# A change to a kernel

A Trainium2 kernel in Tile for eight cores. Each change is traced through the code before it is run; then its result is given, and at the end why.

## The inputs

From the reference program:

~~~python
D_MODEL = 1024
BATCH = 1
SEQ = 256
DEPTH = 2
HEAD_DIM = 64
MIX_WIDTH = 768
MEM_HEADS = 4
MEM_WIDTH = MEM_HEADS * HEAD_DIM
N_MEM = 256
A_Q_HEADS = MIX_WIDTH // HEAD_DIM
A_KV_HEADS = 4
A_GROUP = A_Q_HEADS // A_KV_HEADS
WINDOW = 128
BLOCK = 128
B_HEADS = MIX_WIDTH // (2 * HEAD_DIM)
B_VDIM = 2 * HEAD_DIM
Q_BLOCK = 128
D_FF = 3584
N_EXPERTS = 8
TOP_K = 2
MOE_BLOCK = 128
EPS = 1e-6
NEG_INF = -1e30
N_EVEN = (DEPTH + 1) // 2
N_ODD = DEPTH // 2
A_QW = A_Q_HEADS * HEAD_DIM
A_KVW = A_KV_HEADS * HEAD_DIM
A_IN = A_QW + 2 * A_KVW + MEM_WIDTH
B_IN = 3 * MIX_WIDTH + MEM_WIDTH
OUT_IN = MIX_WIDTH + MEM_WIDTH
kernel_name = 'hybrid_swa_diffattn_memory_moe_encoder'
_drawn_inputs = setup_float32
def setup_float32(seed: int = 0) -> dict:
    key = jax.random.key(0)
    ks = jax.random.split(key, 20)
    f32 = jnp.float32
    def w(k, shape, fan_in):
        return jax.random.normal(k, shape, f32) * fan_in ** -0.5
    x = jax.random.normal(ks[0], (BATCH, SEQ, D_MODEL), f32)
    mem = jax.random.normal(ks[1], (BATCH, N_MEM, D_MODEL), f32)
    norm_g = 1.0 + 0.05 * jax.random.normal(ks[2], (DEPTH, 4, D_MODEL), f32)
    mem_norm_g = 1.0 + 0.05 * jax.random.normal(ks[3], (D_MODEL,), f32)
    w_mem_kv = w(ks[4], (D_MODEL, 2 * MEM_WIDTH), D_MODEL)
    a_w_in = w(ks[5], (N_EVEN, D_MODEL, A_IN), D_MODEL)
    a_sink = 0.5 * jax.random.normal(ks[6], (N_EVEN, A_Q_HEADS), f32)
    a_w_out = w(ks[7], (N_EVEN, OUT_IN, D_MODEL), OUT_IN)
    b_w_in = w(ks[8], (N_ODD, D_MODEL, B_IN), D_MODEL)
    b_lambda = 0.1 * jax.random.normal(ks[9], (N_ODD, 4, HEAD_DIM), f32)
    b_subln_g = 1.0 + 0.05 * jax.random.normal(ks[10], (N_ODD, B_VDIM), f32)
    b_w_out = w(ks[11], (N_ODD, OUT_IN, D_MODEL), OUT_IN)
    ffn_w_gate = w(ks[12], (N_EVEN, D_MODEL, D_FF), D_MODEL)
    ffn_w_up = w(ks[13], (N_EVEN, D_MODEL, D_FF), D_MODEL)
    ffn_w_down = w(ks[14], (N_EVEN, D_FF, D_MODEL), D_FF)
    moe_w_router = w(ks[15], (N_ODD, D_MODEL, N_EXPERTS), D_MODEL)
    moe_w_gate = w(ks[16], (N_ODD, N_EXPERTS, D_MODEL, D_FF), D_MODEL)
    moe_w_up = w(ks[17], (N_ODD, N_EXPERTS, D_MODEL, D_FF), D_MODEL)
    moe_w_down = w(ks[18], (N_ODD, N_EXPERTS, D_FF, D_MODEL), D_FF)
    return {'x': x, 'mem': mem, 'norm_g': norm_g, 'mem_norm_g': mem_norm_g, 'w_mem_kv': w_mem_kv,
            'a_w_in': a_w_in, 'a_sink': a_sink, 'a_w_out': a_w_out,
            'b_w_in': b_w_in, 'b_lambda': b_lambda, 'b_subln_g': b_subln_g, 'b_w_out': b_w_out,
            'ffn_w_gate': ffn_w_gate, 'ffn_w_up': ffn_w_up, 'ffn_w_down': ffn_w_down,
            'moe_w_router': moe_w_router, 'moe_w_gate': moe_w_gate, 'moe_w_up': moe_w_up, 'moe_w_down': moe_w_down}
def setup_float32(seed=0):
    import zlib
    import numpy as np
    out = dict(_drawn_inputs(seed))
    spreads = {}
    factors = {}
    for name, (base, spread) in spreads.items():
        noise = np.random.default_rng([zlib.crc32(name.encode()), seed]).standard_normal(out[name].shape)
        drawn = base * np.exp(spread * noise) if base else spread * noise
        out[name] = jnp.asarray(drawn.astype(out[name].dtype))
    for name, factor in factors.items():
        out[name] = (out[name] * factor).astype(out[name].dtype)
    return out
def setup_inputs():
    return {k: jnp.asarray(v).astype(jnp.bfloat16) for k, v in setup_float32(0).items()}
~~~

## The kernel

This version passes the check below. Parts that the changes do not touch are left out, as marked.

~~~python
import math
import numpy as np
from concourse import bass, mybir
from concourse import dve_ops
from concourse.masks import make_identity
F32 = mybir.dt.float32
BF = mybir.dt.bfloat16
HF = mybir.dt.float16
ACT = mybir.ActivationFunctionType
ALU = mybir.AluOpType
AX = mybir.AxisListType
ds = bass.ds
G8 = [list(range(8))]
EPS = 1e-6
CORE = ("core_a", "core_b", "hbm")
def input_shard_spec():
    return {
        "ffn_w_gate": (None, None, CORE),
        "ffn_w_up": (None, None, CORE),
        "ffn_w_down": (None, CORE, None),
        "b_w_out": (None, CORE, None),
        "moe_w_gate": (None, None, None, CORE),
        "moe_w_up": (None, None, None, CORE),
        "moe_w_down": (None, None, CORE, None),
    }
# ... lines 26 to 38 left out
    ct = np.zeros((8, 128, 8), np.float32)
# ... lines 40 to 46 left out
def kernel(tc, ins, outs):
    nc = tc.nc
    out = outs[0]
    V, S, P, T, SY = nc.vector, nc.scalar, nc.gpsimd, nc.tensor, nc.sync
# ... lines 51 to 56 left out
    ET = mybir.EngineType
    with ExitStack() as es:
        cst = es.enter_context(tc.sbuf_pool(name="cst", bufs=1))
        sb = es.enter_context(tc.sbuf_pool(name="sb", bufs=1))
        wp = es.enter_context(tc.sbuf_pool(name="wp", bufs=NBUF))
        psp = es.enter_context(tc.psum_pool(name="psp", bufs=1))
        es.enter_context(tc.manual_schedule(engines={ET.PE, ET.SP, ET.Activation, ET.DVE, ET.Pool}))
        def ps(tag, shape, dt=F32):
            return psp.tile(shape, dt, name=f"ps_{tag}", tag=f"bank{tag}")
        def t(shape, dt, name, tag=None, pool=None, bufs=None):
            kw = {}
            if tag:
                kw["tag"] = tag
            if bufs:
                kw["bufs"] = bufs
            return (pool or sb).tile(shape, dt, name=name, **kw)
        def dep(inst, on):
            tc.add_manual_dep(inst.ins, on.ins.name, mybir.DependencyInfo(mybir.DependencyClass.Sync, mybir.DependencyReason.DATA), reason="pace")
        x_v = ins["x"][0].rearrange("(b p) d -> p b d", p=128)
        m_v = ins["mem"][0].rearrange("(b p) d -> p b d", p=128)
        xt = t([128, 2, 1024], BF, "xt", "A")
        mt = t([128, 2, 1024], BF, "mt", "B")
        gst = t([80, 128], BF, "gst", pool=cst)
        SY.dma_start(out=xt[:, 0, :], in_=x_v[:, 0, :])
        S.dma_start(out=gst[0:64, :], in_=ins["norm_g"][:, :, :].rearrange("l n (c p) -> (l n c) p", p=128))
        SY.dma_start(out=xt[:, 1, :], in_=x_v[:, 1, :])
        S.dma_start(out=gst[64:72, :], in_=ins["mem_norm_g"][:].rearrange("(c p) -> c p", p=128))
        S.dma_start(out=gst[72:73, :], in_=ins["b_subln_g"][:, :])
        S.preload_act_table_set("natural_log_exp_and_others")
        pid = nc.partition_id()
        grp = pid // 2
        blk = pid % 2
        aw = ins["a_w_in"][0].rearrange("(c p) f -> p c f", p=128)
        wa = t([128, 8, 384], BF, "wa", "W6")
        wv = t([128, 8, 64], BF, "wv")
        SY.dma_start(out=wa[:, :, 0:192], in_=aw[:, :, ds(grp * 192, 192)])
        SY.dma_start(out=wa[:, :, 256:320], in_=aw[:, :, ds(grp * 64 + 768, 64)])
        SY.dma_start(out=wa[:, :, 192:256], in_=aw[:, :, ds(grp * 64 + 1280, 64)])
        ct = t([128, 8], F32, "ct", pool=cst)
        SY.dma_start(out=ct[:], in_=ct_d[ds(pid, 1), :, :].rearrange("o p f -> (o p) f"))
        d0 = t([128, 256], BF, "d0", pool=cst)
        SY.dma_start(out=d0[:], in_=dist0_d[ds(blk, 1), :, :].rearrange("o p f -> (o p) f"))
        sinkb = t([128, 3], BF, "sinkb", pool=cst)
        SY.dma_start(out=sinkb[:], in_=ins["a_sink"][:, ds(grp * 3, 3)].partition_broadcast(128).rearrange("p o f -> p (o f)"))
        SY.dma_start(out=mt[:, 0, :], in_=m_v[:, 0, :])
        SY.dma_start(out=mt[:, 1, :], in_=m_v[:, 1, :])
        SY.dma_start(out=wv[:], in_=aw[:, :, ds(grp * 64 + 1024, 64)])
        mw = ins["w_mem_kv"].rearrange("(c p) f -> p c f", p=128)
        wmk = t([128, 8, 64], BF, "wmk")
        wmv = t([128, 8, 64], BF, "wmv")
        SY.dma_start(out=wmk[:], in_=mw[:, :, ds(grp * 64, 64)])
        SY.dma_start(out=wmv[:], in_=mw[:, :, ds(grp * 64 + 256, 64)])
        wo = t([128, 2, 1024], BF, "wo", "G")
        SY.dma_start(out=wo[:, 0, :], in_=ins["a_w_out"][0, ds(grp * 192, 128), :])
        SY.dma_start(out=wo[0:64, 1, :], in_=ins["a_w_out"][0, ds(grp * 192 + 128, 64), :])
        SY.dma_start(out=wo[64:128, 1, :], in_=ins["a_w_out"][0, ds(grp * 64 + 768, 64), :])
        d1 = t([128, 2, 256], BF, "d1", pool=cst)
        SY.dma_start(out=d1[:], in_=dist1_d[:, :, :])
        lamb = t([128, 4, 64], BF, "lamb", pool=cst)
        SY.dma_start(out=lamb[:], in_=ins["b_lambda"][0].partition_broadcast(128))
        stream = []
        pads = []
        def zero_pads():
            while pads:
                P.memset(pads.pop()[64:128, 3, :], 0.0)
        def piece(dst, src):
            stream.append((dst, src))
        def feed(n, after=None):
            for _ in range(n):
                if not stream:
                    return
                d, s_ = stream.pop(0)
                i = SY.dma_start(out=d, in_=s_)
                if after is not None:
                    dep(i, after)
                    after = None
        def gu_view(w):
            return w.rearrange("(c p) f -> p c f", p=128)
        def queue_expert(g, u, d, fill=False):
            wt = wp.tile([128, 8, 896], BF, name="wgu", tag="gu")
            wd = wp.tile([128, 4, 1024], BF, name="wdn", tag="wd")
            if fill:
                piece(wd[64:128, 3, :], d[384:448, :])
            else:
                pads.append(wd)
            for o, w in ((0, g), (448, u)):
                for hf in range(2):
                    piece(wt[:, 4 * hf:4 * hf + 4, o:o + 448], gu_view(w)[:, 4 * hf:4 * hf + 4, :])
            piece(wd[0:64, 3, :], d[384:448, :])
            piece(wd[:, 0:2, :], d[0:256, :].rearrange("(k p) d -> p k d", p=128))
            piece(wd[:, 2, :], d[256:384, :])
            return wt, wd
        fw, fwd = queue_expert(ins["ffn_w_gate"][0], ins["ffn_w_up"][0], ins["ffn_w_down"][0])
        feed(7)
        bw = ins["b_w_in"][0].rearrange("(c p) f -> p c f", p=128)
        ismem = pid // 6
        midx = (pid - 6) * ismem
        wm1 = t([128, 8, 256], BF, "wm1", "H0")
        mcol = nc.snap(midx * 128, min_val=0, max_val=128)
        piece(wm1[:, :, 0:128], mw[:, :, ds(mcol, 128)])
        piece(wm1[:, :, 128:256], mw[:, :, ds(mcol + 256, 128)])
        wb = t([128, 8, 384], BF, "wb", "W6")
        hidx = nc.snap(pid * (1 - ismem) * 128, min_val=0, max_val=640)
        piece(wb[:, :, 0:128], bw[:, :, ds(nc.snap(pid * 128 + ismem * 1536, min_val=0, max_val=2432), 128)])
        piece(wb[:, :, 128:256], bw[:, :, ds(hidx + 768, 128)])
        piece(wb[:, :, 256:384], bw[:, :, ds(hidx + 1536, 128)])
        wbo = t([128, 1024], BF, "wbo")
        piece(wbo[:], ins["b_w_out"][0])
        wr = t([128, 8, 8], BF, "wr", pool=cst)
        piece(wr[:], ins["moe_w_router"][0].rearrange("(c p) e -> p c e", p=128))
        gw, uw, dw = ins["moe_w_gate"][0], ins["moe_w_up"][0], ins["moe_w_down"][0]
        experts = [queue_expert(gw[e], uw[e], dw[e]) for e in range(NPRE - 1)]
        ident = t([128, 128], BF, "ident", pool=cst)
        make_identity(nc, ident[:])
        onesf = t([128, 128], F32, "onesf", pool=cst)
        P.memset(onesf[:], 1.0)
        epst = t([128, 1], F32, "epst", pool=cst)
        P.memset(epst[:], EPS)
        identh = t([128, 128], HF, "identh", pool=cst)
        P.tensor_copy(identh[:], ident[:])
        wz = t([128, 512], BF, "wz", pool=cst)
        V.memset(wz[:], 0.0)
        onesb = t([128, 128], BF, "onesb", pool=cst)
        V.memset(onesb[:], 1.0 / 1024)
        ones128 = t([128, 128], BF, "ones128", pool=cst)
        V.memset(ones128[:], 1.0 / 128)
        def warm(n, bank, cols=512):
            if n <= 0:
                return
            w = ps(bank, [128, 512])
            for i in range(n):
                T.matmul(w[:, 0:cols], onesb[:], wz[:, 0:cols], start=True, stop=True)
        warm(W0, 7)
        gps = ps(0, [128, 80], BF)
        T.transpose(gps[:, 0:73], gst[0:73, :], ident[0:73, 0:73])
        gT = t([128, 80], F32, "gT", pool=cst)
        V.tensor_copy(gT[:, 0:73], gps[:, 0:73])
        def gcols(l, n):
            return gT[:, (l * 4 + n) * 8:(l * 4 + n) * 8 + 8]
        scr = t([128, 1024], BF, "scr", "H2")
        ss = t([128, 4], F32, "ss", pool=cst)
        rs = t([128, 4], F32, "rs", pool=cst)
        xgT = t([128, 8, 256], HF, "xgT", "C")
        mgT = t([128, 8, 256], HF, "mgT", "D")
        xres = t([128, 8, 2, 16], F32, "xres")
        def stats(src, i, col):
            S.activation(scr[:], src[:, i, :], ACT.Square, accum_out=ss[:, col:col + 1])
        def trans(src, i, dst, gc, bank, res):
            tp = ps(bank, [128, 8, 128], BF)
            for c in range(8):
                T.transpose(tp[:, c, :], src[:, i, c * 128:(c + 1) * 128], ident[:])
            if gc is None:
                V.tensor_copy(dst[:, :, i * 128:(i + 1) * 128], tp[:])
            else:
                V.tensor_tensor(dst[:, :, i * 128:(i + 1) * 128], tp[:], gc.unsqueeze(2).to_broadcast([128, 8, 128]), ALU.mult)
            if res:
                V.tensor_copy(xres[:, :, i, :], tp[:, :, ds(pid * 16, 16)])
        def rstd(dst, src, scale, n=128):
            S.activation(dst, src, ACT.Ln, bias=epst[0:n, 0:1], scale=scale)
            S.activation(dst, dst, ACT.Exp, scale=-0.5)
        rB = t([128, 2, 256], F32, "rB")
        dg = t([128, 2, 128], F32, "dg", "dgx")
        def rbcast(s_, bank):
            rps = ps(bank, [128, 256])
            for i in range(2):
                V.tensor_scalar(dg[:, i, :], ident[:], rs[:, 2 * s_ + i:2 * s_ + i + 1], None, ALU.mult)
                T.matmul(rps[:, i * 128:(i + 1) * 128], onesf[:], dg[:, i, :], start=True, stop=True)
            V.tensor_copy(rB[:, s_, :], rps[:])
        stats(xt, 0, 0)
        stats(xt, 1, 1)
        trans(xt, 0, xgT, gcols(0, 0), 2, True)
        trans(xt, 1, xgT, gcols(0, 0), 3, True)
        rstd(rs[:, 0:2], ss[:, 0:2], 1.0 / 1024)
        warm(W1, 7)
        qps = ps(6, [128, 2, 128])
        def qproj(j):
            for c in range(8):
                T.matmul(qps[:, j, :], wa[:, c, j * 128:(j + 1) * 128], xgT[:, c, ds(blk * 128, 128)], start=(c == 0), stop=(c == 7))
        qproj(0)
        rbcast(0, 1)
        stats(mt, 0, 2)
        stats(mt, 1, 3)
        V.tensor_copy(wa[:, :, 320:384], wa[:, :, 256:320])
        bias0 = t([128, 4, 256], F32, "bias0", "F")
        P.memset(bias0[:, 3, :], 0.0)
        nsink = t([128, 4], F32, "nsink", pool=cst)
        P.memset(nsink[:], 1.0e30)
        P.tensor_scalar(nsink[:, 0:3], sinkb[:], -1.0, None, ALU.mult)
        for h in range(3):
            P.tensor_scalar(bias0[:, h, :], d0[:], ct[:, h:h + 1], None, ALU.mult)
        st = t([128, 4, 257], F32, "st", "E")
        P.tensor_copy(st[:, :, 256], nsink[:])
        wmks = t([128, 8, 64], HF, "wmks", "km")
        wmvs = t([128, 8, 64], HF, "wmvs")
        gmem = gT[:, 64:72]
        P.tensor_tensor(wmks[:], wmk[:], gmem.unsqueeze(2).to_broadcast([128, 8, 64]), ALU.mult)
        P.tensor_tensor(wmvs[:], wmv[:], gmem.unsqueeze(2).to_broadcast([128, 8, 64]), ALU.mult)
        zero_pads()
        kps = ps(7, [128, 256])
        for c in range(8):
            T.matmul(kps[:], wa[:, c, 256:384], xgT[:, c, :], start=(c == 0), stop=(c == 7))
        qproj(1)
        kT = t([128, 256], HF, "kT", "kk")
        V.tensor_tensor(kT[:], kps[:], rB[:, 0, :], ALU.mult)
        qT = t([128, 2, 128], HF, "qT", "qq")
        rq = rB[:, 0, ds(blk * 128, 128)]
        V.scalar_tensor_tensor(qT[:], qps[:], 0.125, rq.unsqueeze(1).to_broadcast([128, 2, 128]), ALU.mult, ALU.mult)
        trans(mt, 0, mgT, None, 2, False)
        spA = ps(4, [128, 2, 256])
        spB = ps(5, [128, 2, 256])
        T.matmul(spA[:, 0, :], qT[0:64, 0, :], kT[0:64, :], start=True, stop=True)
        T.matmul(spB[:, 0, :], qT[64:128, 0, :], kT[64:128, :], start=True, stop=True)
        T.matmul(spA[:, 1, :], qT[0:64, 1, :], kT[0:64, :], start=True, stop=True)
        heads = [spA[:, 0, :], spB[:, 0, :], spA[:, 1, :], spB[:, 1, :]]
        nmx = t([128, 4], F32, "nmx")
        sm = t([128, 4], F32, "sm")
        rd = t([128, 4], F32, "rd")
        pe = t([128, 4, 258], HF, "pe", "H3")
        dgr = t([128, 4, 128], HF, "dgr", "dgx")
        pT = t([128, 4, 2, 128], HF, "pT", "P2")
        def scores(n, bias, st_, st2, pe_, nm_, sm_, src, init):
            V.custom_op(dve_ops.TENSOR_TENSOR_REDUCE_ADD_MIN, out=st_, in0=src, in1=bias, s0=init, s1=-1.0, accum_out=nm_)
            S.activation(pe_, st2, ACT.Exp, scale=-1.0, bias=nm_, accum_out=sm_)
        def score0(h):
            scores(h, bias0[:, h, :], st[:, h, 0:256], st[:, h, :], pe[:, h, 0:257], nmx[:, h:h + 1], sm[:, h:h + 1], heads[h], nsink[:, h:h + 1])
        rstd(rs[:, 2:4], ss[:, 2:4], 1.0 / 1024)
        score0(0)
        trans(mt, 1, mgT, None, 3, False)
        rbcast(1, 1)
        score0(1)
        score0(2)
        mkps = ps(7, [128, 256])
        for c in range(8):
            T.matmul(mkps[64:128, :], wmks[:, c, :], mgT[:, c, :], start=(c == 0), stop=(c == 7))
        mkT = t([128, 256], HF, "mkT", "mm")
        V.tensor_tensor(mkT[64:128, :], mkps[64:128, :], rB[64:128, 1, :], ALU.mult)
        T.matmul(spB[:, 1, :], qT[64:128, 1, :], mkT[64:128, :], start=True, stop=True)
        score0(3)
        vps = ps(6, [128, 2, 64])
        for i in range(2):
            for c in range(8):
                T.matmul(vps[:, i, :], xgT[:, c, i * 128:(i + 1) * 128], wv[:, c, :], start=(c == 0), stop=(c == 7))
        vt = t([128, 2, 64], HF, "vt")
        for i in range(2):
            S.activation(vt[:, i, :], vps[:, i, :], ACT.Copy, scale=rs[:, i:i + 1])
        def norm_t(hp):
            V.reciprocal(rd[:, 2 * hp:2 * hp + 2], sm[:, 2 * hp:2 * hp + 2])
            for h in (2 * hp, 2 * hp + 1):
                V.tensor_scalar(dgr[:, h, :], identh[:], rd[:, h:h + 1], None, ALU.mult)
            ptp = ps(2 + hp, [128, 2, 2, 128])
            for hh in range(2):
                for kb in range(2):
                    T.matmul(ptp[:, hh, kb, :], pe[:, hp * 2 + hh, kb * 128:(kb + 1) * 128], dgr[:, hp * 2 + hh, :], start=True, stop=True)
            return ptp
        ptp = norm_t(0)
        S.copy(pT[:, 0:2], ptp[:])
        mvps = ps(6, [128, 2, 64])
        for i in range(2):
            for c in range(8):
                T.matmul(mvps[:, i, :], mgT[:, c, i * 128:(i + 1) * 128], wmvs[:, c, :], start=(c == 0), stop=(c == 7))
        mvt = t([128, 2, 64], HF, "mvt")
        for i in range(2):
            S.activation(mvt[:, i, :], mvps[:, i, :], ACT.Copy, scale=rs[:, 2 + i:3 + i])
        ptp = norm_t(1)
        S.copy(pT[:, 2], ptp[:, 0])
        V.tensor_copy(pT[:, 3], ptp[:, 1])
        ops0 = ps(4, [128, 2, 128])
        for h in range(4):
            lo = (h % 2) * 64
            for kb in range(2):
                lhs = vt[:, kb, :] if h < 3 else mvt[:, kb, :]
                T.matmul(ops0[lo:lo + 64, h // 2, :], lhs, pT[:, h, kb, :], start=(kb == 0), stop=(kb == 1))
        mixT = t([128, 2, 128], HF, "mixT", "mx")
        V.tensor_copy(mixT[:], ops0[:])
        osend = t([128, 8, 8, 16], HF, "osend", "K1")
        for half in range(2):
            op = ps(6 + half, [128, 4, 128])
            for cc in range(4):
                c = half * 4 + cc
                for k in range(2):
                    T.matmul(op[:, cc, :], wo[:, k, c * 128:(c + 1) * 128], mixT[:, k, :], start=(k == 0), stop=(k == 1))
            dst = osend[:, :, half * 4:half * 4 + 4, :].rearrange("p s c t -> p c s t")
            src = op[:].rearrange("p c (s t) -> p c s t", s=8)
            fl = (V.tensor_copy if half == 0 else S.copy)(dst, src)
        orecv = t([128, 8, 8, 16], HF, "orecv", "H1")
        def exchange(pairs, **pat):
            with tc.collective(replica_groups=G8, shared_outs=[d for d, _ in pairs], sems=len(pairs)) as cc:
                ns = [cc.remote_dma_broadcast_einops(d, s_, remote_sem=cc.sems[i], **pat) for i, (d, s_) in enumerate(pairs)]
                for i, (d, _) in enumerate(pairs):
                    cc.wait_inc(cc.sems[i], ns[i], acquire=[d])
        def a2a(dst, src):
            exchange([(dst[:, :, 4 * h:4 * h + 4, :].rearrange("p r c n -> p r (c n)"), src[:, :, 4 * h:4 * h + 4, :].rearrange("p r c n -> p r (c n)"))
                      for h in range(2)], rearrange="R p S f -> S p R f")
        def allgather(dst, src):
            exchange([(dst[:, :, 4 * h:4 * h + 4, :].rearrange("p r c n -> p r (c n)"), src[:, 4 * h:4 * h + 4].rearrange("p c b t -> p (c b t)"))
                      for h in range(2)], repeat="R p f -> S p R f")
        a2a(orecv, osend)
        feed(NF1)
        feed(NF2, fl)
        warm(4, 7)
        lscr = t([128, 2, 64], F32, "lscr", pool=cst)
        lsum = t([128, 2], F32, "lsum", pool=cst)
        for i in range(2):
            V.tensor_tensor(lscr[:, i, :], lamb[:, 2 * i, :], lamb[:, 2 * i + 1, :], ALU.mult)
            V.reduce_sum(lsum[:, i:i + 1], lscr[:, i, :], axis=AX.X)
        S.activation(lsum[:], lsum[:], ACT.Exp)
        lam_init = 0.8 - 0.6 * math.exp(-0.3)
        nlam = t([128, 1], F32, "nlam", pool=cst)
        V.tensor_tensor(nlam[:], lsum[:, 1:2], lsum[:, 0:1], ALU.subtract)
        V.tensor_scalar(nlam[:], nlam[:], lam_init, ct[:, 4:5], ALU.subtract, ALU.mult)
        hf = t([128, 1], F32, "hf", pool=cst)
        V.tensor_scalar(hf[:], ct[:, 4:5], -0.5, None, ALU.mult)
        gsub = t([128, 1], F32, "gsub", pool=cst)
        V.tensor_scalar(gsub[:], gT[:, 72:73], 1.0 - lam_init, ct[:, 4:5], ALU.mult, ALU.mult)
        V.tensor_tensor(gsub[:], gsub[:], ct[:, 5:6], ALU.add)
        def rms_stat(src_cbt, nm):
            sq = t([128, 8, 2, 16], BF, f"sq{nm}", "sq", bufs=2)
            S.activation(sq[:], src_cbt, ACT.Square)
            warm(WS, 7)
            mp = ps(1, [128, 32])
            for c in range(8):
                T.matmul(mp[:], onesb[:], sq[:, c, :, :].rearrange("p b t -> p (b t)"), start=(c == 0), stop=(c == 7))
            r = t([128, 32], F32, f"r{nm}", "rr", bufs=2)
            rstd(r[:], mp[:], 1.0)
            return r[:].rearrange("p (b t) -> p b t", b=2).unsqueeze(1).to_broadcast([128, 8, 2, 16])
        def gbc(l, n):
            return gcols(l, n).unsqueeze(2).unsqueeze(3).to_broadcast([128, 8, 2, 16])
        def post_norm(o_cbt, l, n, xin, nm, dt=F32):
            u = t([128, 8, 2, 16], F32, f"u{nm}", "u", bufs=2)
            V.tensor_tensor(u[:], o_cbt, gbc(l, n), ALU.mult)
            r = rms_stat(o_cbt, nm)
            warm(WP, 7)
            V.tensor_tensor(u[:], u[:], r, ALU.mult)
            xo = t([128, 8, 2, 16], dt, f"x{nm}", "xo" if dt == F32 else "h4b", bufs=3 if dt == F32 else 1)
            V.tensor_tensor(xo[:], u[:], xin[:], ALU.add)
            return xo
        def pre_norm(xin, l, n, nm, dt=HF):
            r = rms_stat(xin[:], nm)
            warm(WQ, 7)
            u = t([128, 8, 2, 16], F32, f"u{nm}", "u", bufs=2)
            V.tensor_tensor(u[:], xin[:], gbc(l, n), ALU.mult)
            h = t([128, 8, 2, 16], dt, f"h{nm}", "h", bufs=2)
            return h, V.tensor_tensor(h[:], u[:], r, ALU.mult), u, r
        o1 = ps(0, [128, 8, 2, 16])
        for h in range(2):
            for g in range(4):
                last = T.matmul(o1[:, 4 * h:4 * h + 4].rearrange("p c b t -> p b c t"), identh[:],
                                orecv[:, 2 * g:2 * g + 2, 4 * h:4 * h + 4, :], start=(g == 0), stop=(g == 3))
        x1 = post_norm(o1[:], 0, 1, xres, "1")
        h1, hi, _, _ = pre_norm(x1, 0, 2, "2")
        S.preload_act_table_set("silu_and_others")
        wm1s = t([128, 8, 256], HF, "wm1s", "H3")
        V.tensor_tensor(wm1s[:], wm1[:], gmem.unsqueeze(2).to_broadcast([128, 8, 256]), ALU.mult)
        hT = t([128, 8, 8, 32], HF, "hT", "C")
        allgather(hT, h1)
        feed(NF3, hi)
        warm(WX, 7)
        def sw_mul(hid, sg, pa, k):
            pass
        hid = t([128, 4, 256], HF, "hid", "K1")
        V.memset(hid[64:128, 3, :], 0.0)
        sg = t([128, 4, 256], F32, "sg", "A")
        big = t([128, 8, 8, 32], HF, "fsend", "B")
        fb = [ps(2 + i, [128, 2, 256]) for i in range(4)]
        def blkp(j):
            return fb[j // 2][:, j % 2, :]
        first = None
        for h in range(2):
            for j in (3, 0, 4, 6):
                for c in range(4 * h, 4 * h + 4):
                    mm = T.matmul(blkp(j), fw[:, c, j * 128:(j + 1) * 128], hT[:, :, c, :], start=(c == 0), stop=(c == 7))
                if first is None:
                    first = mm
        for j in (3, 0, 4, 1, 5, 2):
            if j in (1, 5, 2):
                for c in range(8):
                    T.matmul(blkp(j), fw[:, c, j * 128:(j + 1) * 128], hT[:, :, c, :], start=(c == 0), stop=(c == 7))
            if j < 4:
                n = 64 if j == 3 else 128
                S.activation(sg[0:n, j, :], blkp(j)[0:n], ACT.Silu)
                if j == 3:
                    V.tensor_tensor(hid[0:64, 3, :], blkp(6)[64:128], sg[0:64, 3, :], ALU.mult)
                if j == 2:
                    V.tensor_tensor(hid[0:64, 2, :], blkp(5)[64:128], sg[0:64, 2, :], ALU.mult)
                    V.tensor_tensor(hid[64:128, 2, :], blkp(6)[0:64], sg[64:128, 2, :], ALU.mult)
            else:
                k = j - 4
                V.tensor_tensor(hid[0:64, k, :], blkp(3 + k)[64:128], sg[0:64, k, :], ALU.mult)
                V.tensor_tensor(hid[64:128, k, :], blkp(4 + k)[0:64], sg[64:128, k, :], ALU.mult)
        S.preload_act_table_set("natural_log_exp_and_others")
        def down_out(get_lhs, rhs_of_k, ks, send, banks):
            pts = [ps(b, [128, 2, 256]) for b in banks]
            def mms(cp, kl):
                for ci in range(2):
                    for k in kl:
                        T.matmul(pts[cp][:, ci, :], get_lhs(k, cp * 2 + ci), rhs_of_k(k), start=(ci == 0 and k == ks[0]), stop=(ci == 1 and k == ks[-1]))
# ... lines 453 to 455 left out
            for cp in range(4):
                mms(cp, ks[-1:] if cp < 2 else ks)
                dst = send[:, :, cp * 2:cp * 2 + 2, :].rearrange("p s c n -> p c s n")
                src = pts[cp][:].rearrange("p c (s n) -> p c s n", s=8)
                last = (V.tensor_copy if cp % 2 == 0 else S.copy)(dst, src)
            return last
        fl = down_out(lambda k, c: fwd[:, k, c * 128:(c + 1) * 128], lambda k: hid[:, k, :], [3, 0, 1, 2], big, (6, 0, 2, 3))
        frecv = t([128, 8, 8, 32], HF, "frecv", "F")
        a2a(frecv, big)
        experts.append(queue_expert(gw[NPRE - 1], uw[NPRE - 1], dw[NPRE - 1]))
        zero_pads()
        feed(NF4, fl)
        km = t([128, 256], F32, "km", "km")
        vm = t([128, 2, 2, 128], F32, "vm", "H2")
        P.memset(vm[:], 0.0)
        kmp = ps(4, [128, 256])
        for c in range(8):
            T.matmul(kmp[:], wm1s[:, c, 0:128], mgT[:, c, :], start=(c == 0), stop=(c == 7))
        V.scalar_tensor_tensor(km[:], kmp[:], ct[:, 5:6], rB[:, 1, :], ALU.mult, ALU.mult)
        vmp = ps(5, [128, 2, 128])
        for i in range(2):
            for c in range(8):
                T.matmul(vmp[:, i, :], mgT[:, c, i * 128:(i + 1) * 128], wm1s[:, c, 128:256], start=(c == 0), stop=(c == 7))
        for i in range(2):
            for a in range(2):
                V.tensor_scalar(vm[:, a, i, a * 64:a * 64 + 64], vmp[:, i, a * 64:a * 64 + 64], rs[:, 2 + i:3 + i], ct[:, 5:6], ALU.mult, ALU.mult)
        bias1 = t([128, 2, 256], F32, "bias1", pool=cst)
        P.tensor_scalar(bias1[:], d1[:], ct[:, 3:4], None, ALU.mult)
        warm(WX, 7)
        def sum8(recv, tag):
            o = ps(tag, [128, 8, 2, 16])
            for h in range(2):
                for r in range(8):
                    last = T.matmul(o[:, 4 * h:4 * h + 4].rearrange("p c b t -> p (c b t)"), identh[:],
                                    recv[:, r, 4 * h:4 * h + 4, :].rearrange("p c n -> p (c n)"), start=(r == 0), stop=(r == 7))
            return o, last
        f1, last = sum8(frecv, 0)
        x2 = post_norm(f1[:], 0, 3, x1, "3")
# ... lines 494 to 496 left out
        feed(NF5, hi)
        warm(WX, 7)
        q1p = ps(4, [128, 256])
        k1p = ps(5, [128, 256])
        v1t = ps(6, [128, 256])
        for h in range(2):
            for i, o in enumerate((q1p, k1p, v1t)):
                for c in range(4 * h, 4 * h + 4):
                    mm = T.matmul(o[:], wb[:, c, i * 128:(i + 1) * 128], hT1[:, :, c, :], start=(c == 0), stop=(c == 7))
        q1 = t([128, 256], HF, "q1", "qq")
        S.activation(q1[:], q1p[:], ACT.Copy, scale=0.125)
        k1 = t([128, 256], HF, "k1", "kk")
        V.scalar_tensor_tensor(k1[:], k1p[:], ct[:, 4:5], km[:], ALU.mult, ALU.add)
        s1 = [ps(2 + a, [128, 2, 256]) for a in range(2)]
        for qb in range(2):
# ... lines 512 to 533 left out
        def norm1(qb):
            for a in range(2):
                i = qb * 2 + a
                V.reciprocal(rd1[:, i:i + 1], sm1[:, i:i + 1])
                V.tensor_scalar(dgr1[:, i, :], identh[:], rd1[:, i:i + 1], None, ALU.mult)
                for kb in range(2):
                    T.matmul(tps[qb][:, a, kb, :], pe1[:, qb, a, kb * 128:(kb + 1) * 128], dgr1[:, qb * 2 + a, :], start=True, stop=True)
# ... lines 541 to 574 left out
        P.affine_select(out=tri[:, 0, :], in_=tri[:, 0, :], compare_op=ALU.is_gt, fill=0.0, base=0, pattern=[[1, 128]], channel_multiplier=-1)
# ... lines 576 to 608 left out
        tp = ps(3, [32, 8, 128], HF)
# ... lines 610 to 624 left out
        hall = t([128, 2, 1032], HF, "hall", "F")
        def gather_rows(dst, src):
            exchange([(dst[:, b, :], src[b * 16:(b + 1) * 16, :]) for b in range(2)], repeat="R t f -> S (R t) f")
        gather_rows(hall, row)
# ... lines 629 to 633 left out
        def zero_gt():
            gt_ = [ps(i, [128, 4, 128]) for i in range(4)]
            for g in gt_:
                T.matmul(g[:].rearrange("p a b -> p (a b)"), onesb[:], wz[:], start=True, stop=True)
            return gt_
        gt0 = zero_gt()
        M = t([128, 2, 8], F32, "M")
# ... lines 641 to 644 left out
        mm = T.matmul(rk[:, 0, :], tri[:, 0, :], Mb[:, 0, :], start=True, stop=True)
# ... lines 646 to 660 left out
        def overflow():
            over.append(nc.values_load(mxi[0:1, 0:1], min_val=0, max_val=256))
        def moe_pass(off, first):
# ... lines 664 to 668 left out
            def onehots(e):
                for b in range(2):
                    (V if e < 2 else P).tensor_scalar(pm[:, b, e, :], io[:, off:off + 128], rks[:, b, e:e + 1], M[:, b, e:e + 1], ALU.is_equal, ALU.mult)
            def gather(e):
                for hf in range(2):
                    pt = gt[(e % 2) * 2 + hf]
                    for ci in range(4):
                        for b in range(2):
                            c = hf * 4 + ci
                            T.matmul(pt[:, ci, :].shape_from_register(srs[e]), hall[:, b, c * 128:(c + 1) * 128],
                                     pm[:, b, e, :].shape_from_register(srs[e]), start=(b == 0), stop=(b == 1))
                    (V.tensor_copy if hf == 0 else S.copy)(xes[e // 2][:, e % 2, hf * 4:hf * 4 + 4, :], pt[:])
            def ctrans(e):
                pc = ps(7 if e % 2 else 4, [128, 257])
                for b in range(2):
                    T.matmul(pc[:, b * 128:(b + 1) * 128], pm[:, b, e, :], ident[:], start=(b == 0), stop=False)
                for b in range(2):
                    T.matmul(pc[:, 256:257], pm[:, b, e, :], hall[:, b, 1024 + e:1025 + e], start=False, stop=(b == 1))
                V.tensor_copy(gs[:, e:e + 1], pc[:, 256:257])
                S.copy(cT[:, e].rearrange("p b t -> p (b t)"), pc[:, 0:256])
# ... lines 689 to 704 left out
            def down(e, wd):
                ys = t([128, 2, 512], HF, "ys", "ys", bufs=2)
                for hf in range(2):
                    yd = ps(7 if hf else 4, [128, 512])
                    for k in range(4):
                        T.matmul(yd[:], hids[e][:, k, :], wd[:, k, hf * 512:(hf + 1) * 512], start=(k == 0), stop=(k == 3))
                    if hf == 0:
                        V.tensor_scalar(ys[:, hf, :], yd[:], gs[:, e:e + 1], None, ALU.mult)
                    else:
                        S.activation(ys[:, hf, :], yd[:], ACT.Copy, scale=gs[:, e:e + 1])
                yss[e] = ys
            def comb(e):
                if e == 0:
                    for i in range(4):
                        yp[i] = ps(i, [128, 2, 8, 32])
                for c in range(8):
                    T.matmul(yp[c // 2][:, c % 2], yss[e][:, c // 4, (c % 4) * 128:(c % 4 + 1) * 128], cT[:, e].rearrange("p b t -> p (b t)"),
                             start=(e == 0 and c % 2 == 0), stop=(e == 7 and c % 2 == 1))
            W = dict(enumerate(experts)) if first else {}
            def need(e):
                if e < 8 and e not in W:
                    W[e] = queue_expert(gw[e], uw[e], dw[e], True)
                    feed(200)
            def ahead(e):
                if first and e + NPRE < 8:
                    W[e + NPRE] = queue_expert(gw[e + NPRE], uw[e + NPRE], dw[e + NPRE], True)
                    feed(200)
# ... lines 732 to 773 left out
            for i in range(4):
                for b in range(2):
                    dst = ysend[:, :, 2 * i:2 * i + 2, b * 16:(b + 1) * 16].rearrange("p s c t -> p c s t")
                    src = yp[i][:].rearrange("p c x y -> p c (x y)")[:, :, b * 128:(b + 1) * 128].rearrange("p c (s t) -> p c s t", s=8)
                    if first:
                        (V.tensor_copy if i % 2 == 0 else S.copy)(dst, src)
                    else:
                        V.tensor_tensor(dst, src, dst, ALU.add)
        moe_pass(0, True)
        if FALLBACK:
            with tc.If(over[0] > 128):
                moe_pass(128, False)
                warm(ALIGN, 4)
        S.preload_act_table_set("natural_log_exp_and_others")
        yrecv = t([128, 8, 8, 32], HF, "yrecv", "D")
        a2a(yrecv, ysend)
        m1, _ = sum8(yrecv, 0)
        xb = post_norm(m1[:], 1, 3, x3, "7", BF)
        tp = ps(2, [32, 8, 128], BF)
        for c in range(8):
            T.transpose(tp[:, c, :], xb[:, c, :, :].rearrange("p b t -> p (b t)"), ident[:])
        orow = t([32, 1024], BF, "orow", "K1")
        V.tensor_copy(orow[:, 0:512], tp[:, 0:4].rearrange("p c d -> p (c d)"))
        S.copy(orow[:, 512:1024], tp[:, 4:8].rearrange("p c d -> p (c d)"))
        ga = t([128, 2, 1024], BF, "ga", "G")
        gather_rows(ga, orow)
        for b in range(2):
            SY.dma_start(out=out[0, b * 128:(b + 1) * 128, :], in_=ga[:, b, :])
NBUF, NPRE = 5, 5
W0, W1, WX, WS, WP, WQ, WH = 0, 0, 8, 2, 7, 4, 4
NF1, NF2, NF3, NF4, NF5, NF6 = 1, 6, 9, 7, 10, 9
FALLBACK = True
ALIGN = 40
~~~

## The check

Each version is built for the chip and then run in the instruction-level simulator with its race detector on. The run must end, and the outputs must be finite and agree with the reference within bounds. A version can fail by a data race, a semaphore race, a deadlock, NaN or inf, wrong values, a read of memory that it has not written, or a refusal by the build. The simulator fills memory that was never written with NaN and refuses most reads of bytes that still belong to an earlier tile. Tile gives a tile its slot at its first write; tiles of one tag take their slots in the order in which the code first writes them, while other ready work may be reordered; a deadlock over slots is found when the kernel is built.

## Change 1, to the kernel above

~~~diff
--- before.py
+++ after.py
@@ -87,25 +87,28 @@
         grp = pid // 2
         blk = pid % 2
         aw = ins["a_w_in"][0].rearrange("(c p) f -> p c f", p=128)
-        wa = t([128, 8, 384], BF, "wa", "W6")
+        wa = t([128, 8, 448], BF, "wa", "W6")
         wv = t([128, 8, 64], BF, "wv")
-        SY.dma_start(out=wa[:, :, 0:192], in_=aw[:, :, ds(grp * 192, 192)])
+        SY.dma_start(out=wa[:, :, 0:256], in_=aw[:, :, ds(grp * 192, 256)])
         SY.dma_start(out=wa[:, :, 256:320], in_=aw[:, :, ds(grp * 64 + 768, 64)])
-        SY.dma_start(out=wa[:, :, 192:256], in_=aw[:, :, ds(grp * 64 + 1280, 64)])
+        SY.dma_start(out=wa[:, :, 384:448], in_=aw[:, :, ds(grp * 64 + 1280, 64)])
+        SY.dma_start(out=mt[:, 0, :], in_=m_v[:, 0, :])
+        SY.dma_start(out=mt[:, 1, :], in_=m_v[:, 1, :])
         ct = t([128, 8], F32, "ct", pool=cst)
         SY.dma_start(out=ct[:], in_=ct_d[ds(pid, 1), :, :].rearrange("o p f -> (o p) f"))
         d0 = t([128, 256], BF, "d0", pool=cst)
         SY.dma_start(out=d0[:], in_=dist0_d[ds(blk, 1), :, :].rearrange("o p f -> (o p) f"))
         sinkb = t([128, 3], BF, "sinkb", pool=cst)
         SY.dma_start(out=sinkb[:], in_=ins["a_sink"][:, ds(grp * 3, 3)].partition_broadcast(128).rearrange("p o f -> p (o f)"))
-        SY.dma_start(out=mt[:, 0, :], in_=m_v[:, 0, :])
-        SY.dma_start(out=mt[:, 1, :], in_=m_v[:, 1, :])
-        SY.dma_start(out=wv[:], in_=aw[:, :, ds(grp * 64 + 1024, 64)])
         mw = ins["w_mem_kv"].rearrange("(c p) f -> p c f", p=128)
         wmk = t([128, 8, 64], BF, "wmk")
         wmv = t([128, 8, 64], BF, "wmv")
         SY.dma_start(out=wmk[:], in_=mw[:, :, ds(grp * 64, 64)])
+        SY.dma_start(out=wv[:], in_=aw[:, :, ds(grp * 64 + 1024, 64)])
         SY.dma_start(out=wmv[:], in_=mw[:, :, ds(grp * 64 + 256, 64)])
+        xown = t([32, 1024], BF, "xown")
+        for b in range(2):
+            SY.dma_start(out=xown[b * 16:(b + 1) * 16, :], in_=ins["x"][0, ds(b * 128 + pid * 16, 16), :])
         wo = t([128, 2, 1024], BF, "wo", "G")
         SY.dma_start(out=wo[:, 0, :], in_=ins["a_w_out"][0, ds(grp * 192, 128), :])
         SY.dma_start(out=wo[0:64, 1, :], in_=ins["a_w_out"][0, ds(grp * 192 + 128, 64), :])
@@ -168,8 +171,6 @@
         experts = [queue_expert(gw[e], uw[e], dw[e]) for e in range(NPRE - 1)]
         ident = t([128, 128], BF, "ident", pool=cst)
         make_identity(nc, ident[:])
-        onesf = t([128, 128], F32, "onesf", pool=cst)
-        P.memset(onesf[:], 1.0)
         epst = t([128, 1], F32, "epst", pool=cst)
         P.memset(epst[:], EPS)
         identh = t([128, 128], HF, "identh", pool=cst)
@@ -186,11 +187,12 @@
             w = ps(bank, [128, 512])
             for i in range(n):
                 T.matmul(w[:, 0:cols], onesb[:], wz[:, 0:cols], start=True, stop=True)
+        gps = ps(0, [128, 80], BF)
         warm(W0, 7)
-        gps = ps(0, [128, 80], BF)
         T.transpose(gps[:, 0:73], gst[0:73, :], ident[0:73, 0:73])
         gT = t([128, 80], F32, "gT", pool=cst)
         V.tensor_copy(gT[:, 0:73], gps[:, 0:73])
+        warm(W1, 7)
         def gcols(l, n):
             return gT[:, (l * 4 + n) * 8:(l * 4 + n) * 8 + 8]
         scr = t([128, 1024], BF, "scr", "H2")
@@ -199,44 +201,50 @@
         xgT = t([128, 8, 256], HF, "xgT", "C")
         mgT = t([128, 8, 256], HF, "mgT", "D")
         xres = t([128, 8, 2, 16], F32, "xres")
-        def stats(src, i, col):
-            S.activation(scr[:], src[:, i, :], ACT.Square, accum_out=ss[:, col:col + 1])
-        def trans(src, i, dst, gc, bank, res):
-            tp = ps(bank, [128, 8, 128], BF)
-            for c in range(8):
-                T.transpose(tp[:, c, :], src[:, i, c * 128:(c + 1) * 128], ident[:])
-            if gc is None:
-                V.tensor_copy(dst[:, :, i * 128:(i + 1) * 128], tp[:])
-            else:
-                V.tensor_tensor(dst[:, :, i * 128:(i + 1) * 128], tp[:], gc.unsqueeze(2).to_broadcast([128, 8, 128]), ALU.mult)
-            if res:
-                V.tensor_copy(xres[:, :, i, :], tp[:, :, ds(pid * 16, 16)])
         def rstd(dst, src, scale, n=128):
             S.activation(dst, src, ACT.Ln, bias=epst[0:n, 0:1], scale=scale)
             S.activation(dst, dst, ACT.Exp, scale=-0.5)
-        rB = t([128, 2, 256], F32, "rB")
-        dg = t([128, 2, 128], F32, "dg", "dgx")
-        def rbcast(s_, bank):
-            rps = ps(bank, [128, 256])
-            for i in range(2):
-                V.tensor_scalar(dg[:, i, :], ident[:], rs[:, 2 * s_ + i:2 * s_ + i + 1], None, ALU.mult)
-                T.matmul(rps[:, i * 128:(i + 1) * 128], onesf[:], dg[:, i, :], start=True, stop=True)
-            V.tensor_copy(rB[:, s_, :], rps[:])
+        dg = t([128, 4, 128], HF, "dg", "dgx")
+        def stats(src, i, col):
+            S.activation(scr[:], src[:, i, :], ACT.Square, accum_out=ss[:, col:col + 1])
+            rstd(rs[:, col:col + 1], ss[:, col:col + 1], 1.0 / 1024)
+        def diag(col):
+            V.tensor_scalar(dg[:, col, :], identh[:], rs[:, col:col + 1], None, ALU.mult)
+        def trans(src, i, col, banks):
+            tps_ = [ps(b, [128, 4, 128]) for b in banks]
+            for c in range(8):
+                T.matmul(tps_[c // 4][:, c % 4, :], src[:, i, c * 128:(c + 1) * 128], dg[:, col, :], start=(c % 4 == 0), stop=(c % 4 == 3))
+            return tps_
+        def evac(tp, dst, i, h, gc, eng):
+            if eng is V:
+                V.tensor_tensor(dst[:, 4 * h:4 * h + 4, i * 128:(i + 1) * 128], tp[:], gc[:, 4 * h:4 * h + 4].unsqueeze(2).to_broadcast([128, 4, 128]), ALU.mult)
+            else:
+                for c in range(4):
+                    S.activation(dst[:, 4 * h + c, i * 128:(i + 1) * 128], tp[:, c, :], ACT.Copy, scale=gc[:, 4 * h + c:4 * h + c + 1])
+        gmem = gT[:, 64:72]
         stats(xt, 0, 0)
         stats(xt, 1, 1)
-        trans(xt, 0, xgT, gcols(0, 0), 2, True)
-        trans(xt, 1, xgT, gcols(0, 0), 3, True)
-        rstd(rs[:, 0:2], ss[:, 0:2], 1.0 / 1024)
-        warm(W1, 7)
-        qps = ps(6, [128, 2, 128])
-        def qproj(j):
-            for c in range(8):
-                T.matmul(qps[:, j, :], wa[:, c, j * 128:(j + 1) * 128], xgT[:, c, ds(blk * 128, 128)], start=(c == 0), stop=(c == 7))
-        qproj(0)
-        rbcast(0, 1)
+        diag(0)
+        tx = trans(xt, 0, 0, (2, 3))
+        evac(tx[0], xgT, 0, 0, gcols(0, 0), V)
+        diag(1)
+        evac(tx[1], xgT, 0, 1, gcols(0, 0), V)
+        tx = trans(xt, 1, 1, (0, 1))
+        evac(tx[0], xgT, 1, 0, gcols(0, 0), V)
+        evac(tx[1], xgT, 1, 1, gcols(0, 0), S)
         stats(mt, 0, 2)
         stats(mt, 1, 3)
-        V.tensor_copy(wa[:, :, 320:384], wa[:, :, 256:320])
+        warm(W2, 7)
+        qps = ps(6, [128, 2, 128])
+        kps = ps(7, [128, 256])
+        for c in range(8):
+            T.matmul(qps[:, 0, :], wa[:, c, 0:128], xgT[:, c, ds(blk * 128, 128)], start=(c == 0), stop=False)
+        for c in range(8):
+            T.matmul(kps[:], wa[:, c, 256:384], xgT[:, c, :], start=(c == 0), stop=(c == 7))
+        for c in range(8):
+            T.matmul(qps[:, 1, :], wa[:, c, 128:256], xgT[:, c, ds(blk * 128, 128)], start=False, stop=(c == 7))
+        P.tensor_copy(wa[:, :, 320:384], wa[:, :, 256:320])
+        P.tensor_copy(wa[:, :, 192:256], wa[:, :, 384:448])
         bias0 = t([128, 4, 256], F32, "bias0", "F")
         P.memset(bias0[:, 3, :], 0.0)
         nsink = t([128, 4], F32, "nsink", pool=cst)
@@ -246,22 +254,11 @@
             P.tensor_scalar(bias0[:, h, :], d0[:], ct[:, h:h + 1], None, ALU.mult)
         st = t([128, 4, 257], F32, "st", "E")
         P.tensor_copy(st[:, :, 256], nsink[:])
-        wmks = t([128, 8, 64], HF, "wmks", "km")
-        wmvs = t([128, 8, 64], HF, "wmvs")
-        gmem = gT[:, 64:72]
-        P.tensor_tensor(wmks[:], wmk[:], gmem.unsqueeze(2).to_broadcast([128, 8, 64]), ALU.mult)
-        P.tensor_tensor(wmvs[:], wmv[:], gmem.unsqueeze(2).to_broadcast([128, 8, 64]), ALU.mult)
         zero_pads()
-        kps = ps(7, [128, 256])
-        for c in range(8):
-            T.matmul(kps[:], wa[:, c, 256:384], xgT[:, c, :], start=(c == 0), stop=(c == 7))
-        qproj(1)
         kT = t([128, 256], HF, "kT", "kk")
-        V.tensor_tensor(kT[:], kps[:], rB[:, 0, :], ALU.mult)
+        V.tensor_copy(kT[:], kps[:])
         qT = t([128, 2, 128], HF, "qT", "qq")
-        rq = rB[:, 0, ds(blk * 128, 128)]
-        V.scalar_tensor_tensor(qT[:], qps[:], 0.125, rq.unsqueeze(1).to_broadcast([128, 2, 128]), ALU.mult, ALU.mult)
-        trans(mt, 0, mgT, None, 2, False)
+        S.activation(qT[:], qps[:], ACT.Copy, scale=0.125)
         spA = ps(4, [128, 2, 256])
         spB = ps(5, [128, 2, 256])
         T.matmul(spA[:, 0, :], qT[0:64, 0, :], kT[0:64, :], start=True, stop=True)
@@ -279,26 +276,30 @@
             S.activation(pe_, st2, ACT.Exp, scale=-1.0, bias=nm_, accum_out=sm_)
         def score0(h):
             scores(h, bias0[:, h, :], st[:, h, 0:256], st[:, h, :], pe[:, h, 0:257], nmx[:, h:h + 1], sm[:, h:h + 1], heads[h], nsink[:, h:h + 1])
-        rstd(rs[:, 2:4], ss[:, 2:4], 1.0 / 1024)
+        diag(2)
+        tm0 = trans(mt, 0, 2, (2, 3))
         score0(0)
-        trans(mt, 1, mgT, None, 3, False)
-        rbcast(1, 1)
+        diag(3)
+        tm1 = trans(mt, 1, 3, (0, 1))
         score0(1)
         score0(2)
-        mkps = ps(7, [128, 256])
-        for c in range(8):
-            T.matmul(mkps[64:128, :], wmks[:, c, :], mgT[:, c, :], start=(c == 0), stop=(c == 7))
-        mkT = t([128, 256], HF, "mkT", "mm")
-        V.tensor_tensor(mkT[64:128, :], mkps[64:128, :], rB[64:128, 1, :], ALU.mult)
-        T.matmul(spB[:, 1, :], qT[64:128, 1, :], mkT[64:128, :], start=True, stop=True)
-        score0(3)
+        evac(tm0[0], mgT, 0, 0, gmem, V)
+        evac(tm0[1], mgT, 0, 1, gmem, V)
+        evac(tm1[0], mgT, 1, 0, gmem, V)
+        evac(tm1[1], mgT, 1, 1, gmem, S)
         vps = ps(6, [128, 2, 64])
         for i in range(2):
             for c in range(8):
                 T.matmul(vps[:, i, :], xgT[:, c, i * 128:(i + 1) * 128], wv[:, c, :], start=(c == 0), stop=(c == 7))
         vt = t([128, 2, 64], HF, "vt")
-        for i in range(2):
-            S.activation(vt[:, i, :], vps[:, i, :], ACT.Copy, scale=rs[:, i:i + 1])
+        mkps = ps(7, [128, 256])
+        for c in range(8):
+            T.matmul(mkps[64:128, :], wmk[:, c, :], mgT[:, c, :], start=(c == 0), stop=(c == 7))
+        mkT = t([128, 256], HF, "mkT", "mm")
+        V.tensor_copy(mkT[64:128, :], mkps[64:128, :])
+        T.matmul(spB[:, 1, :], qT[64:128, 1, :], mkT[64:128, :], start=True, stop=True)
+        score0(3)
+        S.copy(vt[:], vps[:])
         def norm_t(hp):
             V.reciprocal(rd[:, 2 * hp:2 * hp + 2], sm[:, 2 * hp:2 * hp + 2])
             for h in (2 * hp, 2 * hp + 1):
@@ -313,10 +314,9 @@
         mvps = ps(6, [128, 2, 64])
         for i in range(2):
             for c in range(8):
-                T.matmul(mvps[:, i, :], mgT[:, c, i * 128:(i + 1) * 128], wmvs[:, c, :], start=(c == 0), stop=(c == 7))
+                T.matmul(mvps[:, i, :], mgT[:, c, i * 128:(i + 1) * 128], wmv[:, c, :], start=(c == 0), stop=(c == 7))
         mvt = t([128, 2, 64], HF, "mvt")
-        for i in range(2):
-            S.activation(mvt[:, i, :], mvps[:, i, :], ACT.Copy, scale=rs[:, 2 + i:3 + i])
+        S.copy(mvt[:], mvps[:])
         ptp = norm_t(1)
         S.copy(pT[:, 2], ptp[:, 0])
         V.tensor_copy(pT[:, 3], ptp[:, 1])
@@ -351,6 +351,10 @@
             exchange([(dst[:, :, 4 * h:4 * h + 4, :].rearrange("p r c n -> p r (c n)"), src[:, 4 * h:4 * h + 4].rearrange("p c b t -> p (c b t)"))
                       for h in range(2)], repeat="R p f -> S p R f")
         a2a(orecv, osend)
+        xtp = ps(5, [128, 8, 32], BF)
+        for c in range(8):
+            T.transpose(xtp[:, c, :], xown[:, c * 128:(c + 1) * 128], ident[0:32, 0:32])
+        V.tensor_copy(xres[:].rearrange("p c b t -> p c (b t)"), xtp[:])
         feed(NF1)
         feed(NF2, fl)
         warm(4, 7)
@@ -405,12 +409,22 @@
         x1 = post_norm(o1[:], 0, 1, xres, "1")
         h1, hi, _, _ = pre_norm(x1, 0, 2, "2")
         S.preload_act_table_set("silu_and_others")
-        wm1s = t([128, 8, 256], HF, "wm1s", "H3")
-        V.tensor_tensor(wm1s[:], wm1[:], gmem.unsqueeze(2).to_broadcast([128, 8, 256]), ALU.mult)
         hT = t([128, 8, 8, 32], HF, "hT", "C")
         allgather(hT, h1)
         feed(NF3, hi)
-        warm(WX, 7)
+        km = t([128, 256], F32, "km", "km")
+        vm = t([128, 2, 2, 128], F32, "vm", "H2")
+        P.memset(vm[:], 0.0)
+        kmp = ps(6, [128, 256])
+        for c in range(8):
+            T.matmul(kmp[:], wm1[:, c, 0:128], mgT[:, c, :], start=(c == 0), stop=(c == 7))
+        V.tensor_scalar(km[:], kmp[:], ct[:, 5:6], None, ALU.mult)
+        vmp = ps(7, [128, 2, 128])
+        for i in range(2):
+            for c in range(8):
+                T.matmul(vmp[:, i, :], mgT[:, c, i * 128:(i + 1) * 128], wm1[:, c, 128:256], start=(c == 0), stop=(c == 7))
+        for a in range(2):
+            V.tensor_scalar(vm[:, a, :, a * 64:a * 64 + 64], vmp[:, :, a * 64:a * 64 + 64], ct[:, 5:6], None, ALU.mult)
         def sw_mul(hid, sg, pa, k):
             pass
         hid = t([128, 4, 256], HF, "hid", "K1")
@@ -465,20 +479,6 @@
         experts.append(queue_expert(gw[NPRE - 1], uw[NPRE - 1], dw[NPRE - 1]))
         zero_pads()
         feed(NF4, fl)
-        km = t([128, 256], F32, "km", "km")
-        vm = t([128, 2, 2, 128], F32, "vm", "H2")
-        P.memset(vm[:], 0.0)
-        kmp = ps(4, [128, 256])
-        for c in range(8):
-            T.matmul(kmp[:], wm1s[:, c, 0:128], mgT[:, c, :], start=(c == 0), stop=(c == 7))
-        V.scalar_tensor_tensor(km[:], kmp[:], ct[:, 5:6], rB[:, 1, :], ALU.mult, ALU.mult)
-        vmp = ps(5, [128, 2, 128])
-        for i in range(2):
-            for c in range(8):
-                T.matmul(vmp[:, i, :], mgT[:, c, i * 128:(i + 1) * 128], wm1s[:, c, 128:256], start=(c == 0), stop=(c == 7))
-        for i in range(2):
-            for a in range(2):
-                V.tensor_scalar(vm[:, a, i, a * 64:a * 64 + 64], vmp[:, i, a * 64:a * 64 + 64], rs[:, 2 + i:3 + i], ct[:, 5:6], ALU.mult, ALU.mult)
         bias1 = t([128, 2, 256], F32, "bias1", pool=cst)
         P.tensor_scalar(bias1[:], d1[:], ct[:, 3:4], None, ALU.mult)
         warm(WX, 7)
@@ -803,4 +803,5 @@
 W0, W1, WX, WS, WP, WQ, WH = 0, 0, 8, 2, 7, 4, 4
 NF1, NF2, NF3, NF4, NF5, NF6 = 1, 6, 9, 7, 10, 9
 FALLBACK = True
+W2 = 0
 ALIGN = 40
~~~

### Trace

1. Hunks in diff order.
   - `wa` grows to [128, 8, 448], tag W6. Its first DMA fills columns 0:256, the third fills 384:448. The `mt` loads move up and `wv` moves down.
   - New tile `xown` [32, 1024] BF, loaded by two DMAs.
   - `onesf` goes. `gps` (bank 0) and `warm` are reordered.
   - `stats` now also calls `rstd`. `dg` becomes [128, 4, 128] HF. `trans` becomes a matmul against a diagonal into two F32 banks, and `evac` copies it out. `rB` goes.
   - The `qps` (bank 6) and `kps` (bank 7) matmuls are emitted together. After them come two `P.tensor_copy` calls inside `wa`.
   - `wmks`, `wmvs` and the old `kps`/`qproj(1)` go. `kT` and `qT` become plain copies.
   - Memory transposes use banks 2, 3, 0, 1. `wmk`/`wmv` are used raw. `vt`/`mvt` become `S.copy`.
   - `xtp` in bank 5 fills `xres` after `a2a(orecv, osend)`.
   - `wm1s` goes. `km`/`vm` move up to banks 6 and 7, before `hid`.
   - `W2 = 0` is added.

2. The `wa` loads. With grp = 0, columns 0:256 take `aw` columns 0..255. With grp = 3 they take 576..831, inside A_IN = 768 + 512 + 256 = 1536. Columns 192:256 therefore hold 64 columns that are not this group's memory query. Columns 256:320 hold the key weights, from `grp * 64 + 768`. Columns 384:448 hold the memory query weights, from `grp * 64 + 1280`. No DMA writes 320:384.

3. Space. Per partition: `wa` goes from 6144 to 7168 B in W6 (+1024) and `xown` adds 2048. `rB` gives back 2048, `wmvs` 1024 and `onesf` 512. `dg` stays at 1024 B. The visible net is -512 B, so space is not the issue.

4. Is the new `trans` legal? Each `tps_` tile is 4 * 128 * 4 = 2048 B, one bank. c = 0 starts and c = 3 stops, then c = 4 starts the second bank. Matmuls with c = 1, 2, 3 have start=False on disjoint columns whose bits the first start cleared, so they overwrite, as the Trainium skill's PSUM page states for `has_written`. Result: `src[:, i, chunk].T @ diag(rs)`, the transpose with column t scaled by rs of row t. Each `dg` column is written by `diag(col)` before its `trans`: 0, 1, 2, 3. The values hold.

5. Banks at the start. `gps` in bank 0 is read by `V.tensor_copy(gT...)` before `trans(xt, 1, 1, (0, 1))` first writes bank 0. `tm0` reuses 2 and 3 after the `evac` reads of the first `tx`; `tm1` reuses 0 and 1 after the second. Later `ptp` takes 2 and 3 after the `tm0` evacs. Tile orders slot reuse through its releases, and each reader is emitted ahead of the next tile of that bank. No conflict appears.

6. `qps` across two groups in bank 6. `qps[:, 0, :]` starts at c = 0 and never stops; `qps[:, 1, :]` has start=False throughout. The c = 0 start cleared the whole bank's bits, so `qps[:, 1, :]` overwrites at its c = 0 and adds for c = 1..7. `kps` between them is in bank 7 and leaves bank 6 alone. The accumulation is sound.

7. What do those matmuls read? `T.matmul(kps[:], wa[:, c, 256:384], xgT[:, c, :], ...)` reads columns 256:384 at c = 0, c = 3 and c = 7 alike. Step 2 leaves 320:384 without a DMA. The only writer is `P.tensor_copy(wa[:, :, 320:384], wa[:, :, 256:320])`, and it stands after all 24 matmuls. In the earlier version the same copy, on V, stood before the `kps` loop.

8. Can the Pool copy still run ahead of `kps`? Tile derives dependencies from the traced order. When the matmul is traced, no write of 320:384 exists, so it receives no read-after-write edge. When the copy is traced, the earlier readers give it a write-after-read edge, so it waits for the matmuls. That ordering rules out the favourable order. `wa` is also the first tile of tag W6, so no earlier tile in that tag left data there. The first `kps` matmul reads 64 columns in each of 128 partitions that nothing wrote.

9. Consequence of that read. Stationary columns 64..127 produce output partitions 64..127 of `kps`. These become `kT[64:128, :]`, used by `spB[:, 0, :]`, head 1. If the read were tolerated, the NaN fill would pass on to head 1's scores.

10. The second copy has the same order. `qps[:, 1, :]` reads `wa[:, c, 128:256]` while 192:256 still hold the following query or key columns of `aw`. `P.tensor_copy(wa[:, :, 192:256], wa[:, :, 384:448])` follows. So `qT[64:128, 1, :]`, the memory head's query, comes from wrong weights: finite but wrong. This is a second, later fault.

11. `xown` and `xres`. Rows b*16 + t come from x row b*128 + pid*16 + t; for pid = 7 the last row is 255. `xtp` is 8 * 32 * 2 = 512 B, and its column order is (b t), matching `xres`. `xres` is first read in `post_norm(o1[:], 0, 1, xres, "1")`, after the copy. Closed.

12. `km`/`vm` moved up. `wm1` is the first two pieces after the seven `ffn` pieces that `feed(7)` drained; `feed(NF1)` and `feed(NF2, fl)` issue 7 more, namely `wm1` (2), `wb` (3), `wbo` and `wr`. Both halves are traced before `kmp`. `wb` replaces `wa` in W6 after the last `wa` accessors, which are on PE and Pool. `vm` takes H2 after `scr`, last used by `stats(mt, 1, 3)`. `mgT` (tag D) now carries gain and rs, so dropping `rB[:, 1, :]` and `rs` is consistent. Banks 6 and 7 are evacuated from `op` earlier, and `down_out` takes 6 later.
   Parts of `_tables`, `down_out` and `moe_pass` are left out; nothing here rests on them.

13. Weighing. The read of `wa[:, c, 320:384]` before its only write is certain on every schedule and comes early, in the first layer's key projection. The wrong memory query of step 10 is equally certain, but it would surface only in a comparison of outputs. NaN in the scores is a consequence of the first read. The forecast is a failure by a read of never-written memory at the first `kps` matmul, with a NaN report as the nearest alternative naming of the same fault.

Verdict before the run: it reads memory that it has not written, or goes out of bounds (chance of passing: 2 in 100).

### Result

The version read memory that it had not written, or went out of bounds.

~~~text
concourse.bass_interp.WorkerFailure: Worker process crashed during simulation: 1 (exit code 1), 2 (exit code 1), 3 (exit code 1), 4 (exit code 1), 5 (exit code 1), 6 (exit code 1), 7 (exit code 1), 8 (exit code 1)
Worker 1 raised RuntimeError: Attempt to read data for sbuf tensor wa_124 (id: 9) accessed memory that's partially uninitialized
(The other workers' errors are in this exception's `raised`, and on stderr.)
~~~

## Trying a fix

Steps 7 and 8 found this fault: `wa_124` in the message is the `wa` tile whose columns 320:384 lack a writer before the `kps` loop. Both Pool copies must precede the projections; moving the pair also cures step 10's wrong query weights, and keeps the wider load.

~~~diff
--- before.py
+++ after.py
@@ -235,4 +235,6 @@
         stats(mt, 0, 2)
         stats(mt, 1, 3)
+        P.tensor_copy(wa[:, :, 320:384], wa[:, :, 256:320])
+        P.tensor_copy(wa[:, :, 192:256], wa[:, :, 384:448])
         warm(W2, 7)
         qps = ps(6, [128, 2, 128])
@@ -244,6 +246,4 @@
         for c in range(8):
             T.matmul(qps[:, 1, :], wa[:, c, 128:256], xgT[:, c, ds(blk * 128, 128)], start=False, stop=(c == 7))
-        P.tensor_copy(wa[:, :, 320:384], wa[:, :, 256:320])
-        P.tensor_copy(wa[:, :, 192:256], wa[:, :, 384:448])
         bias0 = t([128, 4, 256], F32, "bias0", "F")
         P.memset(bias0[:, 3, :], 0.0)
~~~

Each copy now waits for the DMAs it reads or overwrites, and the matmuls wait for the copies, so all 384 projected columns are written and 192:256 hold the memory query. The copies need only loaded weights, so they close no waiting cycle, and they add no space. The remaining risk is a fault later in the moved bank uses or the `km`/`vm` block, hidden until now; the traced order there looks sound. Chance of passing: 87 in 100.

The patched version passed the check.

The run confirms that the moved pair gives the printed projections written operands; the patched version was not run on a chip. The patch cures the fault and keeps the wider load and the Pool copies. It gives up only the slack of the late copies: `kps` now waits for 320:384 and the second `qps` group for 192:256. Any place after the `wa` loads and before those matmuls would do. No run tested the two moves separately.

## Why change 1 failed

Tile takes dependencies from the order of the code: a read gets a read-after-write edge only from writes traced before it, and a later write waits for that read. That rule, applied to the code's order, decides the case. In the kernel before the change, `V.tensor_copy(wa[:, :, 320:384], ...)` stood before the `kps` loop, and a DMA filled 192:256 with the memory query weights.

A chip would be harmed, by the code (not run): `kT[64:128, :]`, head 1's keys, would come from whatever lay in SBUF, and the memory head's query from wrong weights.

The trace in hindsight. Steps 7 and 8 decided it. Step 3's net of -512 B leaves out `wm1s`, 4096 B per partition and the largest printed tile of tag H3. With it gone the largest printed tile of that tag is `pe`, 2064 B, so the visible change is -2544 B before padding; the conclusion that space is not the issue stands. These counts were made again and hold: 24 matmuls, seven pieces issued by `feed(NF1)` and `feed(NF2, fl)` (`feed(NF3, hi)` issues nine more before `kmp`), 255 as the last row of `xown`. The second fault, in step 10, is absent from the patched version, because its copy moves up too. The run stopped at the first fault, so the failing version's wrong query was not run to a comparison. The pass of the patched version settles, for the simulator only, the checks on the diagonal transpose, the shared start in `qps`, `xown` and the earlier `km`/`vm`.

To carry over. When a change moves an on-chip copy that fills part of an operand, list the column ranges each matmul reads and check that the write of the intended values to each range stands earlier in the code. An earlier write of other values, as in 192:256, avoids the memory error and still gives wrong results. Tile orders a later copy behind the read, not before it.
